# A change to a kernel

A Trainium2 kernel in raw Bass. Each change is traced through the code before it is run; then its result is given, and at the end why.

## The inputs

From the reference program:

~~~python
D_MODEL = 1024
BATCH = 1
SEQ = 256
DEPTH = 2
GRID_W = 64
CTX_LEN = 256
HEAD_DIM = 64
ATTN_WIDTH = D_MODEL // 2
N_Q_HEADS = ATTN_WIDTH // HEAD_DIM
N_KV_HEADS = 2
Q_GROUP = N_Q_HEADS // N_KV_HEADS
KV_WIDTH = N_KV_HEADS * HEAD_DIM
ATTN_SCALE = HEAD_DIM ** -0.5
Q_BLOCK = 128
ROPE_THETA = 10000.0
POOL_WINDOWS = (2, 4, 8, 16)
POOL_WIDTH = D_MODEL - ATTN_WIDTH
POOL_GROUP_DIM = POOL_WIDTH // len(POOL_WINDOWS)
IN_A_WIDTH = ATTN_WIDTH + 2 * KV_WIDTH + POOL_WIDTH
OUT_A_WIDTH = ATTN_WIDTH + POOL_WIDTH
CHUNK = 128
GMLP_WIDTH = D_MODEL
GMLP_GROUPS = 8
GMLP_GROUP_DIM = GMLP_WIDTH // GMLP_GROUPS
D_FF = 2816
N_MOD = 9
EPS = 1e-6
N_EVEN = (DEPTH + 1) // 2
N_ODD = DEPTH // 2
CHUNK_2 = 64
ROPE_BASE = 10000.0
RET_HEADS = 4
RET_DIM = 128
RET_VDIM = 128
ATT_HEADS = 8
ATT_DIM = 64
ATT_LEFT_CHUNKS = 8
REL_CLIP = 128
REL_SIZE = CHUNK_2 - 1 + REL_CLIP + 1
SB_HEADS = 16
SB_DIM = 64
SB_BLOCK = 128
N_EXPERTS = 16
N_GROUPS = 4
TOP_K = 2
D_EXPERT = 512
def setup_inputs(seed=0):
    out = dict(first_inputs(seed))
    for name, value in second_inputs(seed + 1).items():
        if name != "x":
            out[name + "_2"] = value
    return out
def setup_inputs(seed=0):
    import zlib
    import numpy as np
    out = dict(_drawn_inputs(seed))
    spreads = {}
    factors = {'qk_norm_g': 5.309,
     'norm1_g_2': 4.371,
     'att_q_norm_g_2': 5.34,
     'att_k_norm_g_2': 7.848,
     'att_rel_bias_2': 3.883}
    for name, (base, spread) in spreads.items():
        noise = np.random.default_rng([zlib.crc32(name.encode()), seed]).standard_normal(out[name].shape)
        drawn = base * np.exp(spread * noise) if base else spread * noise
        out[name] = __import__('jax').numpy.asarray(drawn.astype(out[name].dtype))
    for name, factor in factors.items():
        out[name] = (out[name] * factor).astype(out[name].dtype)
    return out
~~~

## The kernel

This version passes the check below. Parts that the changes do not touch are left out, as marked.

~~~python
from contextlib import ExitStack
import numpy as np
import concourse.bass as bass
from concourse import mybir
ALU = mybir.AluOpType
ACT = mybir.ActivationFunctionType
AX = mybir.AxisListType
F32 = mybir.dt.float32
F32R = mybir.dt.float32r
P = 128
D = 1024
KT = D // P
S = 256
TT = S // P
FF = 2816
FT = FF // P
GRID_W = 64
THETA = 10000.0
# ... lines 19 to 25 left out
UW = KT * 2 * P
CAP = 96
# ... lines 28 to 34 left out
SLOTS = 4
BANK = 512
SIGMOID, SQRT, EXP_LN, GELU, SILU = 2, 3, 6, 11, 18
# ... lines 38 to 48 left out
FFN_UNITS = [("up", i) for i in range(4)]
# ... lines 50 to 53 left out
Y_BANK = ((4, 0), (4, 1), (5, 0), (5, 1), (6, 0), (6, 1), (7, 0), (2, 0))
# ... lines 55 to 87 left out
)
UNIT0 = {}
_u = 0
# ... lines 91 to 96 stand in the diff
O_FIRST = {"q": 0, "k": 4, "v": 8}
O_SCORES = (4, 6, 8, 10, 14, 15, 18, 19)
O_SUMS = tuple(n + 3 for n in O_SCORES)
O_OUT = (10, 12, 20, 21, 22, 23, 24, 25)
O_STEPS = 27
LIN0 = {"a_in": 0, "a_out": 5, "c_in": 9, "c_out": 17, "e_in": 21, "e_out": 35, "o_in": 39, "o_out": 51}
HEAD0 = {"a": 0, "e": 3, "r": 7}
ROT0 = {"a": 0, "e": 3}
HEAD_NORMS = {"a": (3, 4), "e": (4, 4), "r": (2, 0)}
ROT_BANK_A = (2, 3, 0)
LIN_TILE0 = {"a_in": 0, "c_in": 6, "e_in": 14, "o_in": 28}
UPDATES = {"load": 0, "down0": 16, "a_out": 24, "down1": 32, "down2": 40, "c_out": 48, "down3": 56, "e_out": 64,
           "moe0": 72, "o_out": 80, "moe1": 88}
SPLIT0, _u = {}, 0
# ... lines 111 to 113 left out
    SPLIT0[_name] = _u
# ... lines 115 to 130 left out
TAB, _c = {}, 0
for _name, _n in _TABS:
    TAB[_name] = slice(_c, _c + _n)
    _c += _n
NTABS = _c
NORMS = ((2 * S, 0, 0, 1, 0, "load"), (2 * S, 0, 3, 4, 1, "down0"), (S, 0, 6, 7, 2, "a_out"),
# ... lines 137 to 173 left out
    inv = THETA ** (-np.arange(0, 32, 2) / 32.0)
# ... lines 175 to 177 left out
    inv = THETA ** (-np.arange(0, P, 2) / float(P))
# ... lines 179 to 189 left out
    decay = np.stack([np.where(seen, g ** d, 0.0) * P ** -0.5 for g in gamma])
# ... lines 191 to 194 left out
    before = np.concatenate([strict, np.ones((P, P)), strict], 1)
# ... lines 196 to 203 left out
    def wait(self):
        self.eng.wait_ge(self.sem, self.n)
# ... lines 206 to 219 left out
def wait(eng, sem, value):
    if not isinstance(value, int) or value > 0:
        eng.wait_ge(sem, value)
def row(ap, i):
    return ap[:, bass.ds(i, 1), :].rearrange("p a n -> p (a n)")
def program(nc, x_in, cols_in, tabs_in, pool_w_in, w_sp_in, b_sp_in, router_in, router_b_in, rel_in,
            mod_w, mod_dual, mod_rows, up_w, down_w, lin_w, moe_w, ext_dram, out):
    with ExitStack() as ctx:
# ... lines 228 to 231 left out
        def rounded(name, at, shape):
            return nc.alloc_sbuf_tensor_at(name, shape, F32R, offset=at)
        ring_at = -(-nc.sbuf_base // 32) * 32
        ring = sb("ring", [P, SLOTS, FT * P])
# ... lines 236 to 245 left out
        SG_at = -(-nc.sbuf_base // 32) * 32
        SG = sb("SG", [P, 4, BANK])
        CAT_at = -(-nc.sbuf_base // 32) * 32
        CAT = sb("CAT", [P, KT, S])
        CB_at = -(-nc.sbuf_base // 32) * 32
        CB = sb("CB", [P, NE, S])
        cols = sb("cols", [P, NCOLS])
        tabs_at = -(-nc.sbuf_base // 32) * 32
# ... lines 254 to 256 left out
        w_sp = sb("w_sp", [P, 8, P])
        b_sp_at = -(-nc.sbuf_base // 32) * 32
        b_sp = sb("b_sp", [P, 8, P])
# ... lines 260 to 267 left out
        roots = sb("roots", [P, 2, 2 * S])
# ... lines 269 to 271 left out
        small = sb("small", [P, 64])
        eps = sb("eps", [P, 1])
        work = sb("work", [P, 24, 32])
        combT = rs[0:NE, 0:S]
        PS = ctx.enter_context(nc.psum_tensor("PS", [P, 8, BANK], F32))
        full = [sem(f"weights_full{s}") for s in range(SLOTS)]
        moe_full = [sem(f"moe_full{s}") for s in range(MOE_SLOTS)]
        unit_done = sem("unit_done")
# ... lines 280 to 284 left out
        ld_first, ld_rest, ld_ext, bias_masked = sem("ld_first"), sem("ld_rest"), sem("ld_ext"), sem("bias_masked")
# ... lines 286 to 294 left out
        lin_ready = sem("lin_ready")
        hsq_ready, hms_psum, hn_ready = (
            sem(n) for n in ("hsq_ready", "hms_psum", "hn_ready"))
        rot_psum, rot_ready = sem("rot_psum"), sem("rot_ready")
        pool_psum, pool_ready, poolw_psum = sem("pool_psum"), sem("pool_ready"), sem("poolw_psum")
        at_biased = sem("at_biased")
        at_scores, at_max, at_exp, at_probs, at_tpsum, at_tready, at_out, at_kept = (
            sem(n) for n in ("at_scores", "at_max", "at_exp", "at_probs", "at_tpsum", "at_tready",
                             "at_out", "at_kept"))
        cat_ready = sem("cat_ready")
        v_sums, v_ready, sv_psum = sem("v_sums"), sem("v_ready"), sem("sv_psum")
        v_squared, v_summed = sem("v_squared"), sem("v_summed")
        re_scores, re_decayed, re_out, re_kept = (
            sem(n) for n in ("re_scores", "re_decayed", "re_out", "re_kept"))
# ... lines 309 to 313 left out
        w_high, w_low = sem("w_high"), sem("w_low")
# ... lines 315 to 323 left out
        hr_ready = sem("hr_ready")
# ... lines 325 to 327 left out
        def tab(name):
            return tabs[:, TAB[name]]
        def col(name):
            return cols[:, COL[name]]
# ... lines 332 to 334 left out
        def landed(u):
            return 16 * ((u - (6 * NE if u >= UNIT0["o_in"] else 0)) // SLOTS + 1)
# ... lines 337 to 352 left out
        IN_HIGH = [rounded(f"IN_HIGH{i}", G_at + (7168 + UW * i) * 4, [P, UW])[:, :] for i in range(2)]
        def by_tile(ap):
            return ap.rearrange("p (k c) -> p k c", k=KT)
# ... lines 356 to 361 stand in the diff
            v = g_flat[:, at:at + n]
            if len(shape) == 1:
                return v
            if len(shape) == 2:
                return v.rearrange("p (a b) -> p a b", a=shape[0])
            return v.rearrange("p (a b c) -> p a b c", a=shape[0], b=shape[1])
        A_QK, A_SQ, A_R = scratch(0, 1536), scratch(1536, 1536), scratch(3072, 1536)
        A_V, A_P, A_POOLED = scratch(4608, 4, P), scratch(5120, TT, 512), scratch(6144, 4, S)
        PROBS, PT = scratch(7168, 6, 512), scratch(10240, 2, 512)
        C_U, C_V, C_T = scratch(0, 8, S), scratch(2048, TT, D), scratch(4096, 8, S)
# ... lines 372 to 379 stand in the diff
        def at_width(which, t):
            return 4 * P if which == "a" else (t + 1) * P
        def at_col(what, s, n=1):
            first = {"top": 40, "neg": 46, "sum": 52, "inv": 58}[what] + s % 6
            return small[:, first:first + n]
# ... lines 385 to 419 left out
        at = 2 * KT * WIDE
# ... lines 421 to 432 left out
        PLACE_W = small[:, 26:28]
# ... lines 434 to 464 left out
        def _(sp):
            def load(u, g, turns, count, width, src):
                if isinstance(count, int) and UNIT0["o_in"] <= count - 1 < UNIT0["o_in"] + SLOTS:
                    count = UNIT0["moe0"] + SLOTS + 1 + O_IN_TAKES[u % SLOTS]
                wait(sp, unit_done, count - SLOTS)
                dst = ring[:, u % SLOTS, 0:width]
                if len(src.shape) == 3:
                    dst = dst.rearrange("p (d n) -> p d n", d=src.shape[1])
                sp.dma_start(dst, src).then_inc(full[u % SLOTS], 16)
            def source(w, i):
                return w[bass.ds(i, 1)].rearrange("a p n -> p (a n)")
            def stream(name, n, w, first, width=UW, peel=0):
                u0 = UNIT0[name]
                repeat(sp, n, SLOTS, lambda g, s, i: load(u0 + s, g, 1, i + (u0 + 1), width,
                                                          source(w, i + first)), peel)
# ... lines 480 to 493 left out
            def ffn(f):
                lead, first = 2, UNIT0["ffn%d" % f if f else "up0"]
                def unit(i):
# ... lines 497 to 503 left out
                    kind, at = FFN_UNITS[i]
# ... lines 505 to 515 left out
            def moe(l):
                u0 = UNIT0[f"moe{l}"]
                for p, (e, i) in enumerate(MOE_ORDER):
                    free = u0 + p - MOE_SLOTS + 1 if p >= MOE_SLOTS else u0 - SLOTS + MOE_TAKES[moe_slot(l, p)] + 1
                    sp.wait_ge(unit_done, free)
                    sp.dma_start(moe_ring[:, moe_slot(l, p), :], moe_w[6 * (NE * l + e) + i])\
                        .then_inc(moe_full[moe_slot(l, p)], 16)
            def rest_pass(l):
# ... lines 524 to 526 left out
                with sp.If(sp.value_load(over[0:1, 0:1], min_val=0, max_val=1) > 0):
                    sp.wait_ge(unit_done, u0 + NE * 6)
                    def body(g, s, i):
                        wait(sp, sems["unit"], i - 3)
                        sp.dma_start(ring[:, s, 0:UW], source(moe_w, i + NE * 6 * l)).then_inc(sems[f"full{s}"], 16)
                    repeat(sp, NE * 6, SLOTS, body, peel=1)
                    sp.wait_ge(sems["unit"], NE * 6)
# ... lines 534 to 536 left out
            stream("a_out", 4, lin_w, LIN0["a_out"])
            ffn(1)
            ffn(2)
# ... lines 540 to 546 stand in the diff
            for i, (kind, c) in enumerate(O_UNITS):
                load(UNIT0["o_in"] + i, 0, 0, UNIT0["o_in"] + i + 1, UW, source(lin_w, LIN0["o_in"] + O_FIRST[kind] + c))
            stream("o_out", 4, lin_w, LIN0["o_out"])
# ... lines 550 to 557 left out
        def _(pe):
            mm, tr = pe.matmul, pe.transpose
            def arrived(u, g=0, turns=0):
                pe.wait_ge(full[u % SLOTS], g * (16 * turns) + landed(u))
            def mod_unit(i):
# ... lines 563 to 566 left out
                last.then_inc(unit_done, 1)
# ... lines 568 to 612 left out
            def mean_square(n, d):
                pe.wait_ge(sq_ready, KT * n + d + 1)
                N = NORMS[n][0]
# ... lines 616 to 752 left out
            def lead_products(name, n, bank=0):
                pairs = in_pairs(name, 0, in_high(name, 0))
                for k in range(KT):
                    (h_split if name in SPLIT0 else h_arrived)(n, k)
                    for c in range(2):
                        for j, (w, h) in enumerate(pairs):
                            last = mm(PS[:, bank, c * S:(c + 1) * S], w[:, k, c * P:(c + 1) * P], h[:, k, :],
                                      start=(k + c + j == 0), stop=(k == KT - 1 and j == len(pairs) - 1),
                                      skip_group_check=True)
                return last
            def in_products(name, i, s, dst, weights_move, at):
                pairs = in_pairs(name, i, in_high(name, i))
                for k in range(KT):
                    for j, (w, h) in enumerate(pairs):
                        a, b = (h[:, k, at], w[:, k, :]) if weights_move else (w[:, k, at], h[:, k, :])
                        last = mm(dst, a, b, start=(k + j == 0), stop=(k + j == KT + len(pairs) - 2))
                return last
# ... lines 770 to 787 left out
            def by_tokens(name, n, unit, tile):
                t0 = LIN_TILE0[name] + tile
                def body(g, s, i):
                    in_arrived(name, unit, g, s, i)
                    wait(pe, lin_ready, i + (t0 - 3))
                    for t in range(TT):
                        last = in_products(name, unit + i, s, PS[:, (tile + s) % 4, t * S:(t + 1) * S], True,
                                           slice(t * P, (t + 1) * P))
                    last.then_inc(unit_done, 1)
                repeat(pe, n, SLOTS, body)
# ... lines 798 to 820 left out
            def head_norm(which, sq, mean, chunks=None):
                n, bank = HEAD_NORMS[which]
                for c in chunks or range(n):
                    pe.wait_ge(hsq_ready, HEAD0[which] + c + 1)
                    mm(PS[:, bank + c, :], tab(mean), sq[:, c * BANK:(c + 1) * BANK], start=True, stop=True)\
                        .then_inc(hms_psum, 1)
            def rotation(src, width, rot):
                for c in range(0, width, BANK):
                    n = min(BANK, width - c)
                    mm(PS[:, c // BANK, 0:n], tab(rot), src[:, c:c + n], start=True, stop=True)\
                        .then_inc(rot_psum, 1)
            def attention(which, behind_two=None):
                first = 0 if which == "a" else 16
                for r in range(11):
# ... lines 835 to 865 left out
                    if r >= 3:
# ... lines 867 to 872 left out
                        for k in range(keys):
                            for half in range(2):
# ... lines 875 to 878 left out
                                last = mm(PS[64 * half:64 * half + 64, 6 + i % 2, t * P:(t + 1) * P], v,
                                          PT[:, half, k * P:(k + 1) * P], start=(k == 0), stop=(k == keys - 1),
                                          skip_group_check=True)
                        last.then_inc(at_out, 2)
            def mixer_a():
# ... lines 884 to 894 left out
                def turn_pairs(c):
                    at = slice(c * BANK, min((c + 1) * BANK, 5 * S))
                    pe.wait_ge(hn_ready, c + 1)
                    mm(PS[:, ROT_BANK_A[c], 0:at.stop - at.start], tab("rot_axial"), A_QK[:, at], start=True, stop=True)\
                        .then_inc(rot_psum, 1)
# ... lines 900 to 912 left out
                pe.wait_ge(lin_ready, 6)
# ... lines 914 to 921 left out
                pe.wait_ge(rot_ready, 3)
# ... lines 923 to 929 left out
                pe.wait_ge(at_kept, 4)
                out_proj("a_out", 2)
            def mixer_c():
                by_features("c_in", 4, 0, 0, 4)
                by_tokens("c_in", 4, 4, 4)
                for g in range(8):
                    if g % 4 == 0:
                        pe.wait_ge(v_ready, g // 2 + 2)
                    for t in range(TT):
                        last = mm(PS[:, 4 + g // 2, (g % 2) * S + t * P:(g % 2) * S + (t + 1) * P],
                                  C_V[:, t, g * P:(g + 1) * P], w_sp[:, g, :], start=True, stop=True)
                    if g % 2:
# ... lines 942 to 985 stand in the diff
                        pe.wait_ge(sb_z, p)
                    for cut, keys, queries in ((slice(0, S), slice(0, P), slice(0, S)), (slice(S, S + P), slice(P, S), slice(P, S))):
                        for half in range(2):
# ... lines 989 to 1001 left out
                def pair_out(p):
                    pe.wait_ge(lin_ready, t0 + O_AT["v", p // 2] + 1)
# ... lines 1004 to 1007 left out
                    for t, cut, keys in ((0, slice(0, S), slice(0, S)), (1, slice(P, S), slice(S, S + P))):
                        for half in range(2):
                            at = 128 * p + 64 * half
                            last = mm(PS[64 * half:64 * half + 64, 4 + p % 2, cut], O_V[:, t, at:at + 64], a[:, half, keys],
                                      start=(t == 0), stop=(t == 1), skip_group_check=True)
# ... lines 1013 to 1019 stand in the diff
                        pair_sums(O_SUMS.index(n))
                    if n in O_SCORES:
# ... lines 1022 to 1216 left out
                            last.then_inc(sems["unit"], 1)
# ... lines 1218 to 1227 left out
                            last.then_inc(sems["unit"], 1)
# ... lines 1229 to 1246 left out
        def _(act):
            line = Line(act, act_line)
            af = act.activation
            def load_table(number):
                act.add_instruction(mybir.InstLoadActFuncSet(name=nc.get_next_instruction_name(), ins=[], outs=[],
                                                             act_func_set_id=number))
# ... lines 1253 to 1316 left out
            def split_in(name, i):
                u = UNIT0[name] + i
                act.wait_ge(full[u % SLOTS], landed(u))
                early = i < 2 and name != "o_in"
                act.wait_ge(unit_done, u - 3 if early else max(UNIT0[name], u - 1))
                af(in_high(name, i), by_tile(ring[:, u % SLOTS, 0:UW]), ACT.Copy).then_inc(w_high, 1)
# ... lines 1323 to 1408 left out
            def attention(which):
                first = 0 if which == "a" else 16
                cat0 = 0 if which == "a" else 4
                for r in range(11):
                    if r < 8:
                        W = at_width(which, r % 2)
                        for s in (2 * r, 2 * r + 1):
# ... lines 1416 to 1419 left out
                            af(PROBS[:, s % 6, 0:W], src, ACT.Exp, scale=(0.125 if which == "a" else 1.0),
                               bias=at_col("neg", s), accum_out=at_col("sum", s)).then_inc(at_exp, 1)
                    if 2 <= r <= 9:
                        q = r - 2
                        W = at_width(which, q % 2)
# ... lines 1425 to 1433 left out
            def mixer_a():
                def square(c):
                    w = slice(c * BANK, (c + 1) * BANK)
                    act.wait_ge(lin_ready, c + 1)
                    af(A_SQ[:, w], A_QK[:, w], ACT.Square).then_inc(hsq_ready, 1)
# ... lines 1439 to 1449 left out
                for c in range(2):
                    af(A_POOLED[:, 2 * c:2 * c + 2, :], PS[:, 4 + c, :].rearrange("p (g n) -> p g n", g=2),
                       ACT.Copy).then_inc(pool_ready, 1)
                attention("a")
                out_parts(2, at_kept, 4, cat_ready, 1)
            def mixer_c():
                for t in range(4):
                    evacuate("c_in", t, t, C_U[:, 2 * t:2 * t + 2, :], func=ACT.Gelu_apprx_tanh)
                for t in range(4):
                    cut = slice(t * S, (t + 1) * S)
                    evacuate("c_in", 4 + t, 4 + t, C_V[:, :, cut], func=ACT.Gelu_apprx_tanh)
                    act.wait_ge(lin_ready, LIN_TILE0["c_in"] + 5 + t)
                    for i in range(TT):
                        last = af(C_SQ[:, i, cut], C_V[:, i, cut], ACT.Square, accum_out=small[:, 4 * i + t:4 * i + t + 1])
                    last.then_inc(v_squared, 1)
                act.wait_ge(v_summed, 1)
# ... lines 1466 to 1488 stand in the diff
                    kind, c = O_UNITS[i]
                    act.wait_ge(unit_done, UNIT0["o_in"] + i + 1)
                    src = PS[:, 6 + i % 2, :].rearrange("p (t n) -> p t n", t=2)
# ... lines 1492 to 1496 left out
                    last.then_inc(lin_ready, 1)
                def split_o(i):
                    u = UNIT0["o_in"] + i
                    act.wait_ge(full[u % SLOTS], landed(u))
                    act.wait_ge(unit_done, max(UNIT0["o_in"], u - 2))
                    af(in_high("o_in", i), by_tile(ring[:, u % SLOTS, 0:UW]), ACT.Copy).then_inc(w_high, 1)
                def softplus(p):
# ... lines 1504 to 1508 left out
                    line.wait()
                    line(af(e, e, ACT.Exp, scale=-1.0))
                    line.wait()
                    af(e, e, ACT.Ln, bias=1.0).then_inc(sb_log, 1)
                def weights(p):
                    a = o_work("z", p)
                    act.wait_ge(sb_w, p + 1)
                    af(a, a, ACT.Exp).then_inc(sb_a, 1)
                def kept(p):
                    act.wait_ge(sb_out, p + 1)
                    af(CAT[:, p, :], PS[:, 4 + p % 2, 0:S], ACT.Copy).then_inc(sb_kept, 1)
# ... lines 1520 to 1559 left out
                def outputs(e):
                    act.wait_ge(mo_tready, e0 + e + 1)
                    for n in range(2):
                        if e == NE - 1 and n == 0:
                            act.wait_ge(y_half, l + 1)
                        else:
                            act.wait_ge(unit_done, u0 + MOE_AT[e, 5] + 1)
                        af(YGH[0:CAP, n * BANK:(n + 1) * BANK], PS[0:CAP, n, :], ACT.Copy,
                           scale=PLACE_W[0:CAP, e % 2:e % 2 + 1]).then_inc(mo_yhigh, 1)
# ... lines 1569 to 1574 left out
                def turned(e):
                    act.wait_ge(mo_gtpsum, e0 + e + 1)
                    af(GXH[:, :], PS[:, 0, 0:ET * CAP], ACT.Copy).then_inc(mo_gthigh, 1)
# ... lines 1578 to 1624 left out
                            act.wait_ge(sems["unit"], e * 6 + (f + 1))
# ... lines 1626 to 1681 left out
        def _(dve):
# ... lines 1683 to 1759 left out
            def split_in(name, units):
                for i in units:
                    u = UNIT0[name] + i
                    dve.wait_ge(w_high, SPLIT0[name] + i + 1)
                    tt(by_tile(ring_low[:, u % SLOTS, 0:UW]), by_tile(ring[:, u % SLOTS, 0:UW]), in_high(name, i),
                       ALU.subtract).then_inc(w_low, 1)
# ... lines 1766 to 1852 left out
            def gate_columns(f):
                N = NORMS[FFNS[f][0]][0]
# ... lines 1855 to 1934 left out
            def attention(which, behind_two=None):
# ... lines 1936 to 1938 left out
                for r in range(9):
                    if which == "a" and r == 2:
                        behind_two()
                    if r < 8:
                        W = at_width(which, r % 2)
                        for s in (2 * r, 2 * r + 1):
                            dve.wait_ge(at_scores, first + s + 1)
                            if which == "e":
                                if s >= 6:
                                    dve.wait_ge(at_tpsum, first + s - 5)
                                c0 = P if r % 2 == 0 else 0
# ... lines 1950 to 1953 left out
                                line(dve.tensor_reduce(at_col("top", s), PS[:, s % 4, 0:W], AX.X, ALU.max))
# ... lines 1955 to 1959 left out
                    if r >= 1:
                        q = r - 1
                        W = at_width(which, q % 2)
# ... lines 1963 to 1968 left out
            def mixer_a():
# ... lines 1970 to 1973 left out
                def pooled():
# ... lines 1975 to 1978 left out
                    last.then_inc(cat_ready, 1)
                attention("a", pooled)
                add_out("a_out", 0, 5, 2)
            def mixer_c():
# ... lines 1983 to 1988 left out
                line.wait()
                for half in range(2):
                    for t in range(TT):
                        v = C_V[:, t, half * BANK:(half + 1) * BANK]
                        ts(v, v, small[:, 20 + t:21 + t], None, ALU.mult).then_inc(v_ready, 1)
                def gated(g):
                    dve.wait_ge(dve_line, line.n - (1 if g < 7 else 0))
                    last = dve.tensor_tensor(CAT[:, g, :], C_T[:, g, :], C_U[:, g, :], ALU.mult)
                    if g == 7:
                        last.then_inc(cat_ready, 1)
                for g in range(8):
# ... lines 2000 to 2004 left out
                             in1=b_sp[:, g, :].unsqueeze(1).to_broadcast([P, TT, P]), op0=ALU.mult, op1=ALU.add))
                    if g:
                        gated(g - 1)
# ... lines 2008 to 2030 stand in the diff
                    dve.wait_ge(sb_scores, p + 1)
                    if p >= 6:
# ... lines 2033 to 2035 left out
                def logs(p):
                    z, l = o_work("z", p), o_work("l", p)
                    dve.wait_ge(sb_log, p + 1)
                    stt(out=l, in0=z, scalar=0.0, in1=l, op0=ALU.max, op1=ALU.add).then_inc(sb_l, 1)
# ... lines 2040 to 2141 left out
                def outputs(e):
                    for n in range(2):
                        dve.wait_ge(mo_yhigh, 2 * (e0 + e) + n + 1)
                        w = slice(n * BANK, (n + 1) * BANK)
                        stt(out=YGL[0:CAP, w], in0=PS[0:CAP, n, :], scalar=PLACE_W[0:CAP, e % 2:e % 2 + 1],
                            in1=YGH[0:CAP, w], op0=ALU.mult, op1=ALU.subtract).then_inc(mo_y, 1)
                def gated(e, f):
                    dve.wait_ge(mo_silu, 4 * (e0 + e) + f + 1)
                    w = slice(f * P, (f + 1) * P)
                    if f == 0 and e0 + e:
                        dve.wait_ge(mo_gtpsum, e0 + e)
                    tt(GT[0:CAP, w], GATE[0:CAP, w], PS[0:CAP, 2 + f % 2, P:2 * P], ALU.mult)\
                        .then_inc(mo_g, 1)
                def turned(e):
                    dve.wait_ge(mo_gthigh, e0 + e + 1)
                    tt(GXL[:, :], PS[:, 0, 0:ET * CAP], GXH[:, :], ALU.subtract).then_inc(mo_gtready, 1)
# ... lines 2158 to 2208 left out
                            wait(dve, sems["unit"], e * 6 - 6)
# ... lines 2210 to 2240 left out
    both = np.stack([gate, up], 1).reshape(KT, P, 2, m // P, P)
# ... lines 2242 to 2297 left out
~~~

## The check

Each version is built for the chip and then run in the instruction-level simulator with its race detector on. The run must end, and the outputs must be finite and agree with the reference within bounds. A version can fail by a data race, a semaphore race, a deadlock, NaN or inf, wrong values, a read of memory that it has not written, or a refusal by the build. The simulator fills memory that was never written with NaN and refuses most reads of bytes that still belong to an earlier tile. The race detector takes semaphore waits and drains, with what follows from them, as order. Queue order serves between TensorE's matmuls and transposes, except in the row-tile case below; on another engine it does not order a compute instruction's write after an earlier compute instruction's read, whatever the distance. It also counts as data races, when nothing orders them, two engines on one PSUM bank and 32-partition quadrant, reads included; two matmuls from different row tiles of one tiling mode into one bank and quadrant; and two Pool instructions in which different Q7 cores both read or both write the same 16 partitions, the cores being counted from each operand's start partition. A wait on an engine's compute instruction covers its earlier compute instructions. Most reads of SBUF or PSUM bytes last written under another tensor's name are refused, padding included.

## Change 1, to the kernel above

~~~diff
--- before.py
+++ after.py
@@ -91,6 +91,21 @@
 for _name, _n in UNITS:
     UNIT0[_name] = _u
     _u += _n
+E_UNITS = (("aq", 0), ("ak", 0), ("aq", 1), ("ak", 1), ("av", 0), ("av", 1), ("rq", 0), ("rk", 0), ("rq", 1), ("rk", 1),
+           ("rv", 0), ("rv", 1), ("rg", 0), ("rg", 1))
+E_AT = {unit: i for i, unit in enumerate(E_UNITS)}
+E_FIRST = {"rq": 0, "rk": 2, "aq": 4, "ak": 6, "rg": 8, "rv": 10, "av": 12}
+E_COLS = {"rq": 0, "rk": 1024, "aq": 2048, "ak": 3072}
+E_BUFFER = {2: 0, 3: 1, 4: 2, 5: 0, 6: 1, 7: 2, 8: 0, 9: 1, 10: 0, 11: 1, 12: 0, 13: 1}
+E_BEFORE = {5: 2, 6: 3, 7: 4, 8: 5, 9: 6, 10: 8, 11: 9, 12: 10, 13: 11}
+E_SPLIT_AT = {2 * (i - 2) if i < 10 else 2 * (i - 1): i for i in E_BUFFER}
+E_SCORES = (7, 9, 10, 12, 13, 15, 16, 18)
+E_TURNS = tuple(n + 2 for n in E_SCORES)
+E_OUT = tuple(n + 4 for n in E_SCORES)
+E_MEANS, E_ROTATIONS = (2, 4, 6, 8), (14, 16, 18, 20)
+E_RET_SCORES, E_RET_OUT, E_RET_MEANS = (18, 20, 22, 22), (22, 24), (23, 25)
+E_RET_BANK, E_RET_OUT_BANK = (5, 5, 0, 1), (5, 2)
+E_STEPS = 28
 O_UNITS = (("q", 0), ("k", 0), ("q", 1), ("k", 1), ("v", 0), ("q", 2), ("k", 2), ("q", 3), ("k", 3), ("v", 1),
            ("v", 2), ("v", 3))
 O_AT = {unit: i for i, unit in enumerate(O_UNITS)}
@@ -356,6 +371,8 @@
         def in_high(name, i):
             if name == "o_in":
                 return by_tile(O_HIGH[i % 3])
+            if name == "e_in" and i >= 2:
+                return by_tile(E_HIGH[E_BUFFER[i]])
             return by_tile(FFN_HIGH[2 + i] if i < 2 else IN_HIGH[(i + 1) % 2])
         def scratch(at, *shape):
             n = int(np.prod(shape))
@@ -372,8 +389,16 @@
         C_SQ = CAT[:, :, :].rearrange("p a b -> p (a b)").rearrange("p (t n) -> p t n", t=TT)
         E_QK, E_G = scratch(0, 4096), scratch(4096, 1024)
         E_V = scratch(5120, TT, 1024)
-        E_T, E_R = scratch(7168, 2048), scratch(9216, 2048)
+        E_T = scratch(9728, 1024)
+        E_PROBS, E_PT = scratch(7168, 6, S), scratch(8704, 4, S)
+        w_sp_flat, b_sp_flat = (ap[:, :, :].rearrange("p a b -> p (a b)") for ap in (w_sp, b_sp))
+        E_SQ = [roots[:, i, :] for i in range(2)]
+        E_WIDE = (b_sp_flat[:, BANK:2 * BANK], w_sp_flat[:, BANK:2 * BANK])
+        E_ROT_T, E_ROT_R = w_sp_flat[:, 0:BANK], b_sp_flat[:, 0:BANK]
         BIAS = CB[:, 0:8, :]
+        E_HIGH = (rounded("E_HIGH0", CB_at + 8 * S * 4, [P, UW])[:, :],
+                  rounded("E_HIGH1", tabs_at + TAB["pool"].start * 4, [P, UW])[:, :],
+                  rounded("E_HIGH2", SG_at, [P, UW])[:, :])
         CAT_LOW = by_tile(FFN_HIGH[3])
         OUT_HIGH = [h_parts[:, 4 * i:4 * i + 4, :].rearrange("p a b -> p (a b)").rearrange("p (k c) -> p k c", k=KT)
                     for i in range(2)]
@@ -540,7 +565,8 @@
             stream("c_in", 8, lin_w, LIN0["c_in"])
             stream("c_out", 4, lin_w, LIN0["c_out"])
             ffn(3)
-            stream("e_in", 14, lin_w, LIN0["e_in"])
+            for i, (kind, c) in enumerate(E_UNITS):
+                load(UNIT0["e_in"] + i, 0, 0, UNIT0["e_in"] + i + 1, UW, source(lin_w, LIN0["e_in"] + E_FIRST[kind] + c))
             stream("e_out", 4, lin_w, LIN0["e_out"])
             moe(0)
             rest_pass(0)
@@ -942,44 +968,120 @@
                         last.then_inc(sv_psum, 1)
                 pe.wait_ge(cat_ready, 2)
                 out_proj("c_out", 5)
+            def half_unit(name, units, after, i, c):
+                bank = 6 + i % 2
+                if c == 0:
+                    pe.wait_ge(w_low, SPLIT0[name] + i + 1)
+                    if i >= 2:
+                        pe.wait_ge(lin_ready, LIN_TILE0[name] + i - 1)
+                if i == 0:
+                    last = lead_products(name, after, bank) if c == 0 else None
+                else:
+                    last = in_products(name, i, 0, PS[:, bank, c * S:(c + 1) * S], units[i][0].endswith("v"),
+                                       slice(c * P, (c + 1) * P))
+                if last is not None and (c or i == 0):
+                    last.then_inc(unit_done, 1)
             def mixer_e():
-                by_features("e_in", 10, 0, 0, 6)
-                by_tokens("e_in", 4, 10, 10)
-                pe.wait_ge(lin_ready, LIN_TILE0["e_in"] + 14)
-                rotation(E_QK, 2048, "rot_half")
-                pe.wait_ge(rot_ready, 7)
-                head_norm("e", E_T, "mean64")
-                for h in range(4):
+                t0 = LIN_TILE0["e_in"]
+                halves = (slice(0, 64), slice(64, 128))
+                def scores(r):
+                    i, t = r // 2, r % 2
+                    W, q0, k0 = at_width("e", t), 2048 + i * S + t * P, 3072 + i * S
+                    pe.wait_ge(hn_ready, HEAD0["e"] + 2 * (i // 2) + 2)
+                    for half in range(2):
+                        if r:
+                            pe.wait_ge(at_biased, 2 * r - 1 + half)
+                        mm(PS[:, half, 0:W], E_QK[halves[half], q0:q0 + P], E_QK[halves[half], k0:k0 + W], start=True,
+                           stop=True).then_inc(at_scores, 1)
+                def turns(r):
+                    for half in range(2):
+                        s = 2 * r + half
+                        pe.wait_ge(at_probs, 16 + s + 1)
+                        if r and half == 0:
+                            pe.wait_ge(at_tready, 16 + 2 * r)
+                        for k in range(r % 2 + 1):
+                            last = mm(PS[:, 2, half * S + k * P:half * S + (k + 1) * P], E_PROBS[:, s % 6, k * P:(k + 1) * P],
+                                      tab("flip"), start=True, stop=True)
+                        last.then_inc(at_tpsum, 1)
+                def outputs(r):
+                    i, t = r // 2, r % 2
+                    pe.wait_ge(lin_ready, t0 + E_AT["av", i // 2] + 1)
+                    pe.wait_ge(at_tready, 16 + 2 * r + 2)
+                    if t == 0 and i:
+                        pe.wait_ge(at_kept, 4 + i)
+                    for k in range(t + 1):
+                        for half in range(2):
+                            at = 512 + (2 * i + half) * 64
+                            last = mm(PS[halves[half], 3, t * P:(t + 1) * P], E_V[:, k, at:at + 64],
+                                      E_PT[:, 2 * (r % 2) + half, k * P:(k + 1) * P], start=(k == 0), stop=(k == t),
+                                      skip_group_check=True)
+                    last.then_inc(at_out, 2)
+                def mean_squares(c):
+                    pe.wait_ge(hsq_ready, HEAD0["e"] + c + 1)
+                    if c:
+                        pe.wait_ge(hr_ready, HEAD0["e"] + c)
+                    mm(PS[:, 4, :], tab("mean64"), E_SQ[c % 2], start=True, stop=True).then_inc(hms_psum, 1)
+                def turn_pairs(c):
+                    kind, h = E_UNITS[6 + c]
+                    at = E_COLS[kind] + h * BANK
+                    pe.wait_ge(lin_ready, t0 + 6 + c + 1)
+                    if c == 0:
+                        pe.wait_ge(hr_ready, HEAD0["e"] + 4)
+                    else:
+                        pe.wait_ge(rot_ready, ROT0["e"] + c)
+                    mm(PS[:, 4, :], tab("rot_half"), E_QK[:, at:at + BANK], start=True, stop=True).then_inc(rot_psum, 1)
+                def retention_scores(h):
+                    pe.wait_ge(rot_ready, ROT0["e"] + 2 * (h // 2) + 2)
+                    if h == 1:
+                        pe.wait_ge(re_decayed, 1)
+                    if h == 2:
+                        pe.wait_ge(at_biased, 16)
                     for t in range(TT):
-                        last = mm(PS[:, h, t * S:(t + 1) * S], E_QK[:, 1024 + h * S + t * P:1024 + h * S + (t + 1) * P],
-                                  E_QK[:, h * S:(h + 1) * S], start=True, stop=True)
+                        last = mm(PS[:, E_RET_BANK[h], t * S:(t + 1) * S],
+                                  E_QK[:, 1024 + h * S + t * P:1024 + h * S + (t + 1) * P], E_QK[:, h * S:(h + 1) * S],
+                                  start=True, stop=True)
                     last.then_inc(re_scores, 1)
-                for h in range(4):
-                    pe.wait_ge(re_decayed, h + 1)
-                    for t in range(TT):
-                        last = mm(PS[:, 4 + h // 2, (h % 2) * S:(h % 2 + 1) * S], E_V[:, t, h * P:(h + 1) * P],
-                                  SG[:, h, t * S:(t + 1) * S], start=(t == 0), stop=(t == TT - 1))
-                    last.then_inc(re_out, 1)
-                head_norm("r", E_T[:, 1024:2048], "mean128")
+                def retention_out(c):
+                    pe.wait_ge(lin_ready, t0 + E_AT["rv", c] + 1)
+                    if c:
+                        pe.wait_ge(at_tready, 32)
+                    for h in (2 * c, 2 * c + 1):
+                        pe.wait_ge(re_decayed, h + 1)
+                        for t in range(TT):
+                            last = mm(PS[:, E_RET_OUT_BANK[c], (h % 2) * S:(h % 2 + 1) * S], E_V[:, t, h * P:(h + 1) * P],
+                                      SG[:, h, t * S:(t + 1) * S], start=(t == 0), stop=(t == TT - 1))
+                        last.then_inc(re_out, 1)
+                def retention_means(c):
+                    pe.wait_ge(hsq_ready, HEAD0["r"] + c + 1)
+                    if c:
+                        pe.wait_ge(hr_ready, HEAD0["r"] + 1)
+                    else:
+                        pe.wait_ge(rot_ready, ROT0["e"] + 4)
+                    mm(PS[:, 4, :], tab("mean128"), E_SQ[c], start=True, stop=True).then_inc(hms_psum, 1)
+                for n in range(E_STEPS):
+                    half_unit("e_in", E_UNITS, 6, n // 2, n % 2)
+                    if n in E_OUT:
+                        outputs(E_OUT.index(n))
+                    if n in E_TURNS:
+                        turns(E_TURNS.index(n))
+                    if n in E_MEANS:
+                        mean_squares(E_MEANS.index(n))
+                    if n in E_ROTATIONS:
+                        turn_pairs(E_ROTATIONS.index(n))
+                    if n in E_RET_OUT:
+                        retention_out(E_RET_OUT.index(n))
+                    if n in E_RET_MEANS:
+                        retention_means(E_RET_MEANS.index(n))
+                    for h in range(4):
+                        if n == E_RET_SCORES[h]:
+                            retention_scores(h)
+                    if n in E_SCORES:
+                        scores(E_SCORES.index(n))
                 pe.wait_ge(cat_ready, 4)
-                attention("e")
                 pe.wait_ge(at_kept, 8)
                 out_proj("e_out", 7)
             def mixer_o():
                 t0 = LIN_TILE0["o_in"]
-                def half_unit(i, c):
-                    bank = 6 + i % 2
-                    if c == 0:
-                        pe.wait_ge(w_low, SPLIT0["o_in"] + i + 1)
-                        if i >= 2:
-                            pe.wait_ge(lin_ready, t0 + i - 1)
-                    if i == 0:
-                        last = lead_products("o_in", 8, bank) if c == 0 else None
-                    else:
-                        moves = O_UNITS[i][0] == "v"
-                        last = in_products("o_in", i, 0, PS[:, bank, c * S:(c + 1) * S], moves, slice(c * P, (c + 1) * P))
-                    if last is not None and (c or i == 0):
-                        last.then_inc(unit_done, 1)
                 def pair_scores(p):
                     pe.wait_ge(lin_ready, t0 + O_AT["k", p // 2] + 1)
                     if p:
@@ -1013,7 +1115,7 @@
                     last.then_inc(sb_out, 1)
                 for n in range(O_STEPS):
                     if n < 24:
-                        half_unit(n // 2, n % 2)
+                        half_unit("o_in", O_UNITS, 8, n // 2, n % 2)
                     if n in O_OUT:
                         pair_out(O_OUT.index(n))
                     if n in O_SUMS:
@@ -1466,23 +1568,91 @@
                 af(small[:, 18:20], small[:, 16:18], ACT.Sqrt, scale=1.0 / D, bias=eps[:, 0:1]).then_inc(v_sums, 1)
                 out_parts(5, cat_ready, 2)
             def mixer_e():
-                for t in range(8):
-                    evacuate("e_in", t, t, E_QK[:, t * BANK:(t + 1) * BANK], reverse=t in (4, 5))
-                for t in (8, 9):
-                    evacuate("e_in", t, t, E_G[:, (t - 8) * BANK:(t - 7) * BANK], func=ACT.Silu)
-                for t in range(10, 14):
-                    evacuate("e_in", t, t, E_V[:, :, (t - 10) * S:(t - 9) * S])
-                act.wait_ge(lin_ready, LIN_TILE0["e_in"] + 14)
-                act.wait_ge(rot_ready, 7)
-                head_norm("e", E_QK[:, 2048:4096], E_T, E_R)
-                act.wait_ge(hn_ready, HEAD0["e"] + 4)
-                for c in range(2):
+                def evacuate_e(i):
+                    kind, c = E_UNITS[i]
+                    act.wait_ge(unit_done, UNIT0["e_in"] + i + 1)
+                    src = PS[:, 6 + i % 2, :]
+                    if kind == "rg":
+                        last = af(E_G[:, c * BANK:(c + 1) * BANK], src, ACT.Silu)
+                    elif kind in E_COLS:
+                        dst = E_QK[:, E_COLS[kind] + c * BANK:E_COLS[kind] + (c + 1) * BANK]
+                        if kind == "aq":
+                            dst, src = (ap.rearrange("p (b n) -> p b n", n=P) for ap in (dst, src))
+                            src = src[:, :, ::-1]
+                        last = af(dst, src, ACT.Copy)
+                    else:
+                        at = (512 if kind == "av" else 0) + c * S
+                        last = af(E_V[:, :, at:at + S], src.rearrange("p (t n) -> p t n", t=TT), ACT.Copy)
+                    last.then_inc(lin_ready, 1)
+                def split_e(i):
+                    u = UNIT0["e_in"] + i
+                    act.wait_ge(full[u % SLOTS], landed(u))
+                    act.wait_ge(unit_done, UNIT0["e_in"] + (E_BEFORE[i] + 1 if i in E_BEFORE else 0))
+                    af(in_high("e_in", i), by_tile(ring[:, u % SLOTS, 0:UW]), ACT.Copy).then_inc(w_high, 1)
+                def squares_of(c):
+                    kind, h = E_UNITS[c]
+                    at = E_COLS[kind] + h * BANK
+                    act.wait_ge(lin_ready, LIN_TILE0["e_in"] + c + 1)
+                    if c >= 2:
+                        act.wait_ge(hms_psum, HEAD0["e"] + c - 1)
+                    af(E_SQ[c % 2], E_QK[:, at:at + BANK], ACT.Square).then_inc(hsq_ready, 1)
+                def roots_of(which, c):
+                    act.wait_ge(hms_psum, HEAD0[which] + c + 1)
+                    if which == "r":
+                        act.wait_ge(hn_ready, HEAD0["e"] + 4)
+                    elif c >= 2:
+                        act.wait_ge(hn_ready, HEAD0["e"] + c - 1)
+                    w = E_WIDE[c % 2]
+                    line(af(w, PS[:, 4, :], ACT.Ln, bias=eps[:, 0:1]))
+                    line.wait()
+                    af(w, w, ACT.Exp, scale=-0.5).then_inc(hr_ready, 1)
+                def probabilities(r):
+                    W = at_width("e", r % 2)
+                    for s in (2 * r, 2 * r + 1):
+                        act.wait_ge(at_max, 8 + r + 1)
+                        p = E_PROBS[:, s % 6, 0:W]
+                        af(p, p, ACT.Exp, bias=at_col("neg", s), accum_out=at_col("sum", s)).then_inc(at_exp, 1)
+                def turned(r):
+                    W = at_width("e", r % 2)
+                    act.wait_ge(at_tpsum, 16 + 2 * r + 2)
+                    for half in range(2):
+                        if r >= 2:
+                            act.wait_ge(at_out, 16 + 2 * r - 2)
+                        af(E_PT[:, 2 * (r % 2) + half, 0:W], PS[:, 2, half * S:half * S + W], ACT.Copy).then_inc(at_tready, 1)
+                def kept(i):
+                    act.wait_ge(at_out, 16 + 4 * i + 4)
+                    af(CAT[:, 4 + i, :], PS[:, 3, 0:S], ACT.Copy).then_inc(at_kept, 1)
+                def retained(c):
                     act.wait_ge(re_out, 2 * c + 2)
-                    af(E_T[:, c * BANK:(c + 1) * BANK], PS[:, 4 + c, :], ACT.Copy).then_inc(re_kept, 1)
-                act.wait_ge(re_kept, 2)
-                head_norm("r", E_T[:, 0:1024], E_T[:, 1024:2048], E_R)
-                act.wait_ge(cat_ready, 4)
-                attention("e")
+                    t = E_T[:, c * BANK:(c + 1) * BANK]
+                    af(t, PS[:, E_RET_OUT_BANK[c], :], ACT.Copy).then_inc(re_kept, 1)
+                    act.wait_ge(re_kept, c + 1)
+                    act.wait_ge(hms_psum, HEAD0["e"] + 4)
+                    af(E_SQ[c], t, ACT.Square).then_inc(hsq_ready, 1)
+                load_table(EXP_LN)
+                for n in range(E_STEPS):
+                    if n % 2 == 0 and 2 <= n <= 24:
+                        evacuate_e(n // 2 - 1)
+                    if n in E_MEANS:
+                        squares_of(E_MEANS.index(n))
+                    for i in range(4):
+                        if n == E_OUT[2 * i + 1] + 1:
+                            kept(i)
+                    if n - 1 in E_TURNS:
+                        turned(E_TURNS.index(n - 1))
+                    if n - 1 in E_SCORES:
+                        probabilities(E_SCORES.index(n - 1))
+                    if n - 1 in E_MEANS:
+                        roots_of("e", E_MEANS.index(n - 1))
+                    if n - 1 in E_RET_OUT:
+                        retained(E_RET_OUT.index(n - 1))
+                    if n - 1 in E_RET_MEANS:
+                        roots_of("r", E_RET_MEANS.index(n - 1))
+                    if n in E_SPLIT_AT:
+                        split_e(E_SPLIT_AT[n])
+                load_table(SILU)
+                evacuate_e(12)
+                evacuate_e(13)
                 out_parts(7, at_kept, 8, cat_ready, 4)
             def mixer_o():
                 def evacuate_o(i):
@@ -2008,23 +2178,80 @@
                 gated(7)
                 add_out("c_out", 72, 5, 5)
             def mixer_e():
-                line(ts(small[:, 24:25], col("aq_gain"), 0.125, None, ALU.mult))
-                split_in("e_in", range(2, 14))
-                dve.wait_ge(lin_ready, LIN_TILE0["e_in"] + 14)
-                rotation("e", E_QK, 2048, E_T, E_R, "cos_half", "sin_half")
-                head_norm("e", E_QK[:, 2048:4096], E_R, (small[:, 24:25],) * 2 + (col("ak_gain"),) * 2)
-                for h in range(4):
+                def biased(r):
+                    i, t = r // 2, r % 2
+                    W, c0 = at_width("e", t), P if t == 0 else 0
+                    for s in (2 * r, 2 * r + 1):
+                        dve.wait_ge(at_scores, 16 + s + 1)
+                        if s >= 6:
+                            dve.wait_ge(at_tpsum, 16 + s - 5)
+                        dve.tensor_tensor_reduce(
+                            E_PROBS[:, s % 6, 0:W], PS[:, s % 2, 0:W], BIAS[:, 2 * i + s % 2, c0:c0 + W], 1.0, -3.0e38, ALU.add,
+                            ALU.max, at_col("top", s)).then_inc(at_biased, 1)
+                    dve.wait_ge(at_biased, 2 * r + 2)
+                    ts(at_col("neg", 2 * r, 2), at_col("top", 2 * r, 2), -1.0, None, ALU.mult).then_inc(at_max, 1)
+                def scaled(r):
+                    W = at_width("e", r % 2)
+                    dve.wait_ge(at_exp, 16 + 2 * r + 2)
+                    line(dve.reciprocal(at_col("inv", 2 * r, 2), at_col("sum", 2 * r, 2)))
+                    line.wait()
+                    for s in (2 * r, 2 * r + 1):
+                        p = E_PROBS[:, s % 6, 0:W]
+                        ts(p, p, at_col("inv", s), None, ALU.mult).then_inc(at_probs, 1)
+                def normed(c):
+                    kind, h = E_UNITS[c]
+                    at = E_COLS[kind] + h * BANK
+                    t = E_QK[:, at:at + BANK]
+                    dve.wait_ge(hr_ready, HEAD0["e"] + c + 1)
+                    stt(out=t, in0=t, scalar=small[:, 24:25] if kind == "aq" else col("ak_gain"), in1=E_WIDE[c % 2],
+                        op0=ALU.mult, op1=ALU.mult).then_inc(hn_ready, 1)
+                def rotated(c):
+                    kind, h = E_UNITS[6 + c]
+                    at = E_COLS[kind] + h * BANK
+                    src = E_QK[:, at:at + BANK]
+                    tiles = lambda ap: ap.rearrange("p (a n) -> p a n", n=S)
+                    wide = lambda name: tab(name).unsqueeze(1).to_broadcast([P, TT, S])
+                    dve.wait_ge(lin_ready, LIN_TILE0["e_in"] + 6 + c + 1)
+                    line(tt(tiles(E_ROT_T), tiles(src), wide("cos_half"), ALU.mult))
+                    dve.wait_ge(rot_psum, ROT0["e"] + c + 1)
+                    line(tt(tiles(E_ROT_R), tiles(PS[:, 4, :]), wide("sin_half"), ALU.mult))
+                    line.wait()
+                    tt(src, E_ROT_T, E_ROT_R, ALU.add).then_inc(rot_ready, 1)
+                def decayed(h):
                     dve.wait_ge(re_scores, h + 1)
-                    tt(SG[:, h, :], PS[:, h, :], tab("decay")[:, h * BANK:(h + 1) * BANK], ALU.mult)\
+                    tt(SG[:, h, :], PS[:, E_RET_BANK[h], :], tab("decay")[:, h * BANK:(h + 1) * BANK], ALU.mult)\
                         .then_inc(re_decayed, 1)
-                head_norm("r", E_T[:, 0:1024], E_R, (None, None))
-                dve.wait_ge(hn_ready, HEAD0["r"] + 2)
-                for c in range(2):
+                def retained(c):
+                    t = E_T[:, c * BANK:(c + 1) * BANK]
+                    dve.wait_ge(hr_ready, HEAD0["r"] + c + 1)
+                    tt(t, t, E_WIDE[c], ALU.mult).then_inc(hn_ready, 1)
+                def gated(c):
                     w = slice(c * BANK, (c + 1) * BANK)
+                    dve.wait_ge(hn_ready, HEAD0["r"] + c + 1)
+                    dve.wait_ge(lin_ready, LIN_TILE0["e_in"] + E_AT["rg", c] + 1)
                     tt(CAT[:, 2 * c:2 * c + 2, :].rearrange("p a n -> p (a n)"), E_T[:, w], E_G[:, w], ALU.mult)\
                         .then_inc(cat_ready, 1)
-                dve.wait_ge(cat_ready, 4)
-                attention("e")
+                line(ts(small[:, 24:25], col("aq_gain"), 0.125, None, ALU.mult))
+                line.wait()
+                dve.wait_ge(bias_masked, 1)
+                for n in range(E_STEPS + 1):
+                    if n - 2 in E_SCORES:
+                        scaled(E_SCORES.index(n - 2))
+                    if n - 2 in E_MEANS:
+                        normed(E_MEANS.index(n - 2))
+                    if n - 1 in E_SCORES:
+                        biased(E_SCORES.index(n - 1))
+                    if n - 1 in E_ROTATIONS:
+                        rotated(E_ROTATIONS.index(n - 1))
+                    for h in range(4):
+                        if n - 1 == E_RET_SCORES[h]:
+                            decayed(h)
+                    if n - 2 in E_RET_MEANS:
+                        retained(E_RET_MEANS.index(n - 2))
+                    if n in E_SPLIT_AT:
+                        split_in("e_in", (E_SPLIT_AT[n],))
+                gated(0)
+                gated(1)
                 add_out("e_out", 144, 2, 7)
             def mixer_o():
                 def masked(p):
~~~

### Trace

1. Hunks, in order.
   - Constants: step tables for a 28-step schedule, three weight-high buffers, retention banks `E_RET_BANK = (5, 5, 0, 1)` and `E_RET_OUT_BANK = (5, 2)`.
   - `in_high`: e_in units from 2 on use `E_HIGH`.
   - Buffers: E_T moves, E_PROBS and E_PT are new, E_SQ lies in `roots`, E_WIDE and E_ROT_* in w_sp/b_sp, E_HIGH over the upper CB, the pool table and SG.
   - sp: e_in weights load in E_UNITS order.
   - PE: shared `half_unit` (banks 6/7); scores in banks 0/1, turns in 2, outputs in 3, means and rotations in 4, retention in 5, 0, 1, 2.
   - PE mixer_o: calls the shared `half_unit`.
   - ACT: evacuations, splits, squares, roots, Exp, turned, kept, retained.
   - DVE: biased, scaled, normed, rotated, decayed, retained, gated, splits.

2. Step values. E_SCORES is 7,9,10,12,13,15,16,18. Turns fall at 9,11,12,14,15,17,18,20 and outputs at 11,13,14,16,17,19,20,22. Means: 2,4,6,8; rotations: 14,16,18,20; retention scores: 18,20,22,22; retention out: 22,24. E_SPLIT_AT places units 2..9 at steps 0,2,...,14 and units 10..13 at 18,20,22,24.

3. Are weight buffers reused too early? Unit 5 reuses buffer 0 after unit 2, and E_BEFORE[5]=2 gives `unit_done >= UNIT0+3`. Unit 8 waits on 5, 10 on 8, 13 on 11: each is the previous user of its buffer. ring_low is safe because the load of unit u waits for `unit_done` u-3, and ACT's split waits for that load. Upper CB is 8*256 = 2048 columns, which equals UW, and SG is 4*512 = 2048. The width of the pool table is in left-out lines, so nothing is claimed for it.

4. Projection banks: unit i uses bank 6+i%2 and waits for `lin_ready` t0+i-1, the evacuation of unit i-2. Unit 0 does both halves in `lead_products` and increments once; its c=1 call leaves `last` None. Later units increment at c=1 only, so there is one increment per unit. Units 12 and 13 are evacuated last, after the SILU table load; unit 13 needs only unit 11's evacuation, at ACT step 24. This closes.

5. Head norms: squares c=2 overwrite E_SQ[0] after `hms_psum` HEAD0+1; roots c=2 overwrite E_WIDE[0] after `hn_ready` HEAD0+1; means c>=1 wait for `hr_ready` HEAD0+c before writing bank 4. scores(0) at step 7 needs `hn_ready` HEAD0+2 from normed(1) at DVE step 6. Closed.

6. Attention: scores(r) writes bank `half` after `at_biased` 2r-1+half, the count reached by s = 2(r-1)+half. The two row tiles use different banks. biased with s=6 waits `at_tpsum` 17, the turn of s=0. turned(2) at ACT 13 waits `at_out` 18, which outputs(0) at PE 11 supplies. outputs(2) at PE 14 waits kept(0) at ACT 14, which needs outputs(1) at PE 13. For the last, turns(7) at PE 20 waits for scaled(7) at DVE 20 and turned(6) at ACT 19. No cycle appears.

7. Does DVE overwrite E_ROT_T while its previous `ADD` still reads it? rotated(1) and rotated(2) come after biased(6) and biased(7). Their `at_scores` come from PE after turn_pairs waited for the previous `rot_ready`. Between rotated(2) at step 19 and rotated(3) at step 21 stands scaled(7) at step 20, whose `line.wait()` waits for a later DVE instruction, and a wait covers earlier ones. Closed by that `line.wait()`.

8. Bank 5, retention scores. At PE 18 retention_scores(0) fills all 512 columns; DVE decayed(0) at step 19 reads them. At PE 20, h=1 waits `re_decayed` 1 and refills bank 5. DVE decayed(1) at step 21 reads `PS[:, E_RET_BANK[h], :]`, the whole of bank 5, and makes `re_decayed` 2.

9. Bank 5, retention out. At PE 22 retention_out(0) loops `for h in (2 * c, 2 * c + 1)` with `pe.wait_ge(re_decayed, h + 1)`. For h=0 that value is 1, which decayed(0) already reached. The next instruction is a matmul with `start=True` into `PS[:, 5, 0:256]`. Those columns hold the t=0 scores of h=1. The wait for 2 comes only before the h=1 products.

10. Does another wait make PE wait for decayed(1) before that matmul? Candidates on PE since retention_scores(1):
   - PE 20 and 21 after it: nothing but `half_unit(10, 1)`, which has no c=0 waits.
   - PE 22 `half_unit(11, 0)`: `w_low` SPLIT0+12 is the DVE split of unit 11 at step 20, before decayed(1) at step 21. `lin_ready` t0+10 is the evacuation of unit 9.
   - outputs(7): `at_tready` 32 comes from ACT turned(7) at step 21, which needs turns(7), which needs scaled(7) at DVE 20. It has t=1, so it makes no `at_kept` wait.
   - retention_out(0): `lin_ready` for rv 0 is the evacuation of unit 10 at ACT 22, needing only `unit_done` from PE 21. Its `at_tready` wait is under `if c`.
   
   ACT steps 20 to 22 before that evacuation wait on unit_done, weight loads, at_out and at_tpsum. None needs DVE step 21. The waits on `rot_ready` ROT0+4 and on `at_biased` 16 come only in retention_scores(2), after retention_out(0). So no chain leads from decayed(1) to the first retention_out matmul.

11. Consequence: a TensorE write and a VectorE read of the same bank, quadrants and bytes are unordered. The Trainium skill's PSUM page says hardware does not arbitrate such a meeting and asks for a semaphore guard per bank and quadrant. Here the only guard counts the wrong head. The conflict does not rest on timing for a detector that, between two engines, accepts only semaphore waits and drains, with what follows from them, as order.

12. Remaining places. retention_out(1) writes bank 2 after `at_tready` 32, the last read of turned. Scores h=2,3 use banks 0 and 1 after `at_biased` 16. retention_means(0) waits for `rot_ready` ROT0+4 before bank 4. SG is written only after PE passed unit 7, whose high part was E_HIGH2. These close.

13. Weighing: no earlier deadlock or unwritten read is shown by the printed lines. The fault is the bank 5 reuse at PE step 22, where the h=0 output is ordered after decayed(0) but not after decayed(1). Wrong values could follow on some schedules, but the unordered access is present on every schedule. The forecast is a data race on PSUM bank 5.

Verdict before the run: it fails with a data race (chance of passing: 6 in 100).

### Result

The version failed with a data race.

~~~text
PsumBankConflict: PSUM bank conflict (core 0): PE WRITE(PS) and the earlier DVE READ(PS) both use PSUM bank 5, partitions 0-31, and nothing orders them: the earlier instruction is DVE instruction #1001 and engine PE is only synchronized with DVE instructions through #997.
Prior Instruction I-24485 : DVE TensorTensor wait:S[re_scores]>=2 out=[dt.float32@SG_set+512:[[2048, 128], [1, 512]]] in=[dt.float32@PS_set+2560:[[4096, 128], [1, 512]], dt.float32@tabs_set+5008:[[7824, 128], [1, 512]]] op=AluOpType.mult  update:S[re_decayed]++1
Current Instruction I-10953 :  PE Matmult wait:S[re_decayed]>=1 out=[dt.float32@PS_set+2560:[[4096, 128], [1, 256]]] in=[dt.float32@SG_set:[[2048, 128], [1, 256]], dt.float32@G_set+5120:[[11264, 128], [1, 128]]] start_tensor_calc=True stop_tensor_calc=False tile_size=(128, 128) tile_position=(0, 0) 
~~~

## Trying a fix

Step 10 found this fault. The DVE read `I-24485` (instruction #1001, `re_scores` 2) is `decayed(1)`; PE write `I-10953`, waiting for `re_decayed` 1, is the first h=0 product. PE is synchronized with DVE only through #997. That product must wait for `re_decayed` 2.

~~~diff
--- before.py
+++ after.py
@@ -1047,5 +1047,5 @@
                         pe.wait_ge(at_tready, 32)
                     for h in (2 * c, 2 * c + 1):
-                        pe.wait_ge(re_decayed, h + 1)
+                        pe.wait_ge(re_decayed, 2 * c + 2)
                         for t in range(TT):
                             last = mm(PS[:, E_RET_OUT_BANK[c], (h % 2) * S:(h % 2 + 1) * S], E_V[:, t, h * P:(h + 1) * P],
~~~

Both heads of a pair now wait for both decays, so bank 5 is written only after `decayed(1)` has read it. No cycle appears: `decayed(1)` at DVE step 21 needs PE only through step 20, and `decayed(3)` at DVE step 23 needs `retention_scores(3)` at PE step 22, before `retention_out(1)` at 24. The remaining risk is a second fault in left-out lines, such as a table overlap or a wrong value that the race hid. Chance of passing: 82 in 100.

The patched version passed the check.

The run confirms that ordering `retention_out(0)` after `decayed(1)` removes the race and that no hidden fault fails the check; the patched version was not run on a chip. The patch cures the fault. For c = 1 it adds order that the banks do not need: the h = 2 products in bank 2 can no longer overlap `decayed(3)`, which reads bank 1.

## Why change 1 failed

The deciding rule, that no two engines may access one PSUM bank and quadrant unordered, is in the check and message. The Trainium skill's PSUM page says a chip does not arbitrate: overlap raises `PSUM_COLLISION` and corrupts data. In the earlier kernel the per-head wait was enough, because scores lay in banks `h` (0 to 3) and outputs in `4 + h // 2`.

The trace in hindsight. The forecast was right, by the right cause. Steps 9 and 10 decided it.

One slip, in step 10: "The waits on `rot_ready` ROT0+4 and on `at_biased` 16 come only in retention_scores(2)". For `rot_ready` the value ROT0+4 is also waited for in `retention_scores(3)` and `retention_means(0)`, as step 12 itself says of the latter. All three follow the first `retention_out(0)` matmul, so the finding stands.

Step 3 left the pool table's width open because those lines are left out; the patched version passed, which settles it for the check. The trace named no second fault, and the run showed none.

To carry over. When a schedule change lets an output reuse the PSUM bank of several heads' scores, check that some chain of waits orders the first output matmul after the last read of that bank by another engine; a wait that counts only the head being multiplied may not.
